# A change to a kernel

A Trainium2 kernel in raw Bass. Each change is traced through the code before it is run; then its result is given, and at the end why.

## The inputs

From the reference program:

~~~python
D_MODEL = 1024
BATCH = 1
SEQ = 1024
DEPTH = 1
DEC_BATCH = 8
DEC_SEQ = 4
PAST_LEN = 256
PAGE_SIZE = 128
HEAD_DIM = 64
W_FOX = D_MODEL // 4
W_NSA = D_MODEL // 4
W_HG = D_MODEL // 2
H_FOX = W_FOX // HEAD_DIM
H_NSA = W_NSA // HEAD_DIM
DK_HG = 128
DV_HG = 128
H_HG = W_HG // DV_HG
N_NSA_BRANCH_KV = 6
P_IN = 3 * W_FOX + H_FOX + W_NSA + N_NSA_BRANCH_KV * HEAD_DIM + 3 * H_NSA + 2 * H_HG * DK_HG + 2 * W_HG
Q_BLOCK = 128
FOX_FGATE_BIAS = 4.0
CMP_LEN = 32
CMP_STRIDE = 16
CMP_HIDDEN = 128
SLC_LEN = 64
SLC_TOPN = 16
N_LOCAL_FORCED = 2
WINDOW = 512
N_BUCKETS = 32
MAX_DIST = 128
HG_CHUNK = 64
N_EXPERTS = 16
N_GROUPS = 4
E_PER_GROUP = N_EXPERTS // N_GROUPS
TOPK = 2
D_EXPERT = 256
ALPHA = (2 * DEPTH) ** 0.25
BETA = (8 * DEPTH) ** -0.25
EPS = 1e-5
NEG = -1e30
BIG = 1e30
TINY = 1e-30
F32 = jnp.float32
kernel_name = 'hybrid_fox_nsa_hgrn2_grouped_moe_step'
~~~

The reference program's inputs, by name, type and shape:

~~~text
x_prompt: float32 [1, 1024, 1024]
x_sample: float32 [8, 4, 1024]
cache_fox_kv: float32 [1, 20, 128, 2, 4, 64]
cache_fox_logf: float32 [1, 20, 128, 4]
cache_nsa_kv: float32 [1, 20, 128, 4, 64]
state_nsa_win: float32 [1, 8, 256, 2, 64]
state_hgrn: float32 [1, 8, 4, 128, 128]
page_table: int32 [8, 2]
ln_in_g: float32 [1024]
ln_in_b: float32 [1024]
w_in: float32 [1, 1024, 3472]
b_in: float32 [1, 3472]
hg_lb_logits: float32 [1, 512]
hg_norm_g: float32 [1, 128]
nsa_cmp_w1: float32 [1, 2, 32, 64, 128]
nsa_cmp_w2: float32 [1, 2, 128, 64]
nsa_cmp_pe: float32 [1, 2, 32, 64]
rel_bias_table: float32 [32, 4]
w_out: float32 [1, 1024, 1024]
ln1_g: float32 [1, 1024]
ln1_b: float32 [1, 1024]
router_w: float32 [1024, 16]
router_bias: float32 [16]
exp_w1: float32 [1, 16, 1024, 256]
exp_w3: float32 [1, 16, 1024, 256]
exp_w2: float32 [1, 16, 256, 1024]
ln2_g: float32 [1, 1024]
ln2_b: float32 [1, 1024]
~~~

## The kernel

This version passes the check below. Parts that the changes do not touch are left out, as marked.

~~~python
import math
from contextlib import ExitStack
import numpy as np
import concourse.bass as bass
from concourse import mybir
F32 = mybir.dt.float32
I32 = mybir.dt.int32
ALU = mybir.AluOpType
ACT = mybir.ActivationFunctionType
AXX = mybir.AxisListType.X
P = 128
D = 1024
NC = D // P
SEQ = 1024
DB, DS = 8, 4
NS = DB * DS
NTOK = SEQ + NS
NT = 9
# ... lines 19 to 23 left out
NE, FE = 16, 256
HR = 64
HALVES = NE + (2 * NTOK - NE) // HR
SEG = HALVES // 4
TILES = HALVES // 2
SLOTS = HALVES * HR
# ... lines 30 to 47 left out
ROUTED = (range(0, 4), range(4, 6), range(6, 9))
SERVED = (0, 1, 2, 3, 4, 5, 6, 8, 7)
FIRST = 17
SK = PAST + NS
SKC = SK + NCMPS
def rows(t):
    return P if t < 8 else NS
def bucket(n):
    return n if n < 16 else min(31, 16 + int(np.float32(math.log(n / 16)) / math.log(8) * 16 + 1e-6))
CONST = {}
def shape_constants():
    parts, at = [], 0
# ... lines 60 to 74 left out
    q_of, bk = i // 32, i % 32
# ... lines 76 to 97 left out
    put("iota", np.tile(np.arange(P) * 1.0, (P, 1)))
    tokens = np.arange(NT)[None, :] * P + i[:, None]
    put("token_id", np.tile(np.where(tokens < NTOK, tokens, 0), (1, 2)))
# ... lines 101 to 109 left out
    own = np.concatenate([lv[:HR, 1:, :HR], lv[HR:, 1:, HR:]])
# ... lines 111 to 124 left out
        self.sems, self.count, self.at = {}, {}, {}
# ... lines 126 to 136 left out
class Engine:
    def __init__(self, ev, e, name):
        self.ev, self.e, self.name, self.jobs = ev, e, name, {}
    def stage(self, name):
        self.key = f"{name}_by_{self.name}"
    def at(self, event):
        key, n = self.ev.known[event] if self.ev.known else ("counting", 1)
        return self.ev.sem(key), n
    def own(self):
        return self.ev.sem(self.last), self.ev.count[self.last]
    def done(self, *events):
        self.last = self.key
        return self.ev.add(self.key, 1, events)
    def moved(self, key, event=None):
        return self.ev.add(key, 16, [event or key])
# ... lines 152 to 165 left out
    def drained(self, ring, *events):
        return self.done(("drained", ring, self.jobs[ring]), *events)
# ... lines 168 to 171 left out
def program(nc, ctx, I, O_, known):
    ev = Events(nc, ctx, known)
    arena = ctx.enter_context(nc.sbuf_tensor("arena", [P, 53200], F32))
    banks = {r: [ctx.enter_context(nc.psum_tensor(f"{r}{n}", [P, 512], F32))[:, :] for n in range(4)] for r in ("vec", "act")}
# ... lines 176 to 198 left out
    C = {n: consts[:, a:a + w] for n, (a, w) in CONST.items()}
    ident, ones = C["ident"], C["ones"]
    ln_g, ln_b = z.take(D), z.take(D)
    eps_col, eps_out, spare = z.take(1), z.take(1), z.take(2)
    stats, mv, rstd = z.take(NT * 12, NT), z.take(NT * 2, NT), z.take(NT)
# ... lines 204 to 219 left out
    W = [z.take(4096, NC) for _ in range(2)]
# ... lines 221 to 240 left out
    own = z.take(8 * HR, 8)
# ... lines 242 to 272 left out
    X = z.take(NT * D, NT)
# ... lines 274 to 284 left out
    x1T = z.take(NC * NTOK, NC)
# ... lines 286 to 288 left out
    rbias, rw = zr.take(NE), zr.take(NC * 32, NC)
# ... lines 290 to 299 left out
    c12, s12 = zr.take(2 * NT, 2), zr.take(2 * NT, 2)
    s_int, ek_int, change_int = zr.take(2 * NT, 2, dt=I32), zr.take(HALVES, dt=I32), zr.take(HALVES, dt=I32)
    row_of, tile_of, row_token = zr.take(2 * NT), zr.take(2 * NT), zr.take(TILES, dt=I32)
    row_int, tile_int = zr.take(2 * NT, dt=I32), zr.take(2 * NT, dt=I32)
    zi, zx = Zone(z.at), Zone(z.at)
    in_row, in_tile = zi.take(2 * NT * HR, 2 * NT), zi.take(2 * NT * HALVES, 2 * NT)
# ... lines 306 to 311 left out
    in_place, ordered = zx.take(8 * P, 8), zx.take(8 * 40, 8, 5)
# ... lines 313 to 320 left out
    pair = [pairs[n % 3] if n < 5 else spent[n - 5] if n < 7 else [X[:, 2 * (n - 7) + m, :] for m in range(2)] for n in range(NT)]
# ... lines 322 to 324 left out
    ysb = [zy.take(D, 2) for _ in range(2)]
# ... lines 326 to 375 left out
    row_halves = slice(0, HR), slice(HR, P)
# ... lines 377 to 379 left out
    msem = {n: ctx.enter_context(nc.semaphore(f"moe_{n}")) for n in
            ("x0_loaded", "x1_loaded", "gu0_a_loaded", "gu1_a_loaded", "gu2_a_loaded", "gu3_a_loaded", "gu0_b_loaded", "gu1_b_loaded", "gu2_b_loaded", "gu3_b_loaded", "gu_half", "d0_loaded", "d1_loaded", "d2_loaded", "d3_loaded", "xt_filled", "xt_by_act", "xt_by_vec", "gu_filled", "exp_done",
             "silu_steps", "hidden_done", "ht_filled", "ht_done", "dn_filled", "y_left", "y_right", "y0_stored", "y1_stored")}
    x1_rows = nc.dram_tensor("x1_rows", (NTOK, D), F32, kind="Internal").ap()
    y_rows = nc.dram_tensor("y_rows", (SLOTS, D), F32, kind="Internal").ap()
# ... lines 385 to 394 left out
        for dst, src in ((Wgu[:, slot, chunks, 0:FE], I["exp_w1"]), (Wgu[:, slot, chunks, FE:], I["exp_w3"])):
# ... lines 396 to 400 left out
    def _(e):
        E = Engine(ev, e, "sync")
# ... lines 403 to 414 left out
        def load_w(k):
            if k >= 2:
                e.wait_ge(*E.at(("w_in used", k - 2)))
            dst = W_nkvg if k == 6 else W[k % 2]
# ... lines 419 to 438 left out
        e.wait_ge(*E.at("strips stored"))
# ... lines 440 to 450 left out
        e.wait_ge(*E.at(("states stored", H - 1)))
        e.wait_ge(*E.at("strips spread"))
        def load_strips(h):
            at = strip_rows.offset + h * P * STRIPW
            e.dma_start(strip_s[h % 2], bass.AP(strip_rows.tensor, at + 127, [[STRIPW - 1, P], [1, 1024]])).then_inc(*E.moved(f"strip{h % 2}_in", ("strips", h)))
        def load_local_strips(h):
            at = strip_rows.offset + h * P * STRIPW
            e.dma_start(strip_w[h % 2], bass.AP(strip_rows.tensor, at + SLCW + 127, [[STRIPW - 1, P], [1, 640]])).then_inc(*E.moved(f"strip{h % 2}_in", ("strips", h)))
# ... lines 459 to 476 left out
        e.wait_ge(*E.at("decay rows"))
        e.dma_start(decay_rows, tmp9.rearrange("p t n -> p (t n)")[0:8 * H, 0:P]).then_inc(*E.moved("decay_out", "decay rows stored"))
        e.wait_ge(*E.at("decay rows stored"))
# ... lines 480 to 483 left out
        e.wait_ge(*E.at("VC ready"))
# ... lines 485 to 492 left out
        def load_wo(half, chunks):
            cols, name = slice(half * 512, half * 512 + 512), f"wo{half}_in"
            if chunks.start < 4:
                e.dma_start(Wo[half][0:64, chunks, :], wo_rows[0][:, chunks, cols]).then_inc(*E.moved(name))
                e.dma_start(Wo[half][64:128, chunks, :], wo_rows[1][:, chunks, cols]).then_inc(*E.moved(name))
            else:
                e.dma_start(Wo[half][:, chunks, :], wo_rows[2][:, chunks.start - 4:chunks.stop - 4, cols]).then_inc(*E.moved(name))
        load_wo(0, slice(0, 4))
        load_wo(0, slice(4, 8))
        e.dma_start(rw[:, :, 0:NE], I["router_w"].rearrange("(c p) n -> p c n", p=P)).then_inc(*E.moved("router_in"))
        e.dma_start(rbias, bcast(I["router_bias"], NE)).then_inc(*E.moved("router_in"))
        e.dma_start(ln_g, bcast(I["ln1_g"][0], D)).then_inc(*E.moved("ln1_in"))
        e.dma_start(ln_b, bcast(I["ln1_b"][0], D)).then_inc(*E.moved("ln1_in"))
# ... lines 506 to 517 left out
        def load_residual(t):
            e.dma_start(X[:rows(t), t, :], x_spill[:rows(t), t * D:(t + 1) * D]).then_inc(*E.moved(f"xres{t}_in"))
# ... lines 520 to 534 left out
        e.wait_ge(*E.at("x1 normalised"))
        e.dma_start(ln_g, bcast(I["ln2_g"][0], D)).then_inc(*E.moved("ln2_in"))
        e.dma_start(ln_b, bcast(I["ln2_b"][0], D)).then_inc(*E.moved("ln2_in"))
# ... lines 538 to 548 left out
        def next_gate_up(j, p):
            first, second = ((stream, expert_at(stream, j), fresh_at(stream, j)) for stream in (p, 2 + p))
            for part, read in enumerate(("gu_half", "gu_filled")):
# ... lines 552 to 559 left out
        next_gate_up(1, 0)
        next_gate_up(1, 1)
        next_down(1, 0)
        with e.Fori(2, SEG) as j:
            next_gate_up(j, 0)
            next_down(j - 1, 1)
# ... lines 566 to 572 stand in the diff
        e.wait_ge(*E.at("y_out"))
    @block.tensor
    def _(e):
        E = Engine(ev, e, "tensor")
        E.banks = banks
        mm = e.matmul
# ... lines 579 to 637 left out
        def level_products(h, l):
# ... lines 639 to 643 left out
            for c in range(8):
                if l == 0:
                    half, o = c % 2 * HR, c // 2 * HR
# ... lines 647 to 680 left out
        for n, piece in enumerate(pieces_of(0)):
            if n < 3:
                e.wait_ge(*E.at(("xT ready", n)))
# ... lines 684 to 926 left out
        def project_out(t, half, between=None):
# ... lines 928 to 969 left out
        def sample_biases():
            e.wait_ge(*E.at("sample operands"))
# ... lines 972 to 979 left out
            mm(bk[:, 2 * P:SK], LFn, C["s_negtri"], start=False, stop=True).then_inc(*E.filled("vec"))
            e.wait_ge(*E.free("vec"))
            bk = E.bank("vec")
            mm(bk[:, 0:SKC], TX, C["s_onehot"], start=True, stop=True).then_inc(*E.filled("vec"))
            e.wait_ge(*E.free("vec"))
            bk = E.bank("vec")
            mm(bk[:, 0:12], C["s_sel"][:NS, :], GT[:NS, 8, :], start=True, stop=True).then_inc(*E.filled("vec"))
        def sample_scores():
            e.wait_ge(*E.at("sample keys"))
# ... lines 989 to 1014 left out
        def turn_sample_probs():
            for k in range(4):
                e.wait_ge(*E.at(("sample probs", k)))
# ... lines 1018 to 1026 left out
        def sample_values():
            e.wait_ge(*E.at("sample PT"))
# ... lines 1029 to 1053 left out
        def turn_sample_sums():
            e.wait_ge(*E.at("sample sums"))
# ... lines 1056 to 1063 left out
        def turn_x1(t):
            e.wait_ge(*E.at(("x1", t)))
            r = rows(t)
            for half in range(2):
# ... lines 1068 to 1070 left out
                for c in range(4):
                    last = e.transpose(bk[:, c * P:c * P + r], X[:r, t, (4 * half + c) * P:(4 * half + c + 1) * P], ident[:r, :r])
                last.then_inc(*E.filled(ring, ("x1 read", t)))
        def route_logits(g):
            tiles = ROUTED[g]
            a, n = tiles[0] * P, sum(rows(t) for t in tiles)
            e.wait_ge(*E.at(("x1T by act", g)))
            e.wait_ge(*E.at(("x1T by vec", g)))
# ... lines 1079 to 1081 left out
            bk = E.bank("act")
            for c in range(NC):
                o = slice(32 * (c % 4), 32 * (c % 4) + 32)
                last = mm(bk[o, 0:n], rw[:, c, :], x1T[:, c, a:a + n], start=c < 4, stop=c >= 4)
            last.then_inc(*E.filled("act"))
        def late_logits(tiles, bk):
# ... lines 1088 to 1097 stand in the diff
            e.wait_ge(*E.free("act"))
            bk = E.bank("act")
            for n, t in enumerate(ROUTED[g]):
                last = mm(bk[:rows(t), n * NE:(n + 1) * NE], parts[:, n * P:n * P + rows(t)], C["logit_sum"], start=True, stop=True)
            last.then_inc(*E.filled("act"))
        for t in range(7):
# ... lines 1104 to 1106 left out
            if t == 6:
                sum_logits(0)
                for x in ROUTED[1]:
# ... lines 1110 to 1122 left out
            if t == 5:
                for x in ROUTED[0]:
                    turn_x1(x)
            if t == 6:
                sum_logits(1)
        project_samples()
        project_out(7, 0)
        turn_x1(6)
        project_out(7, 1)
        turn_x1(8)
        ahead = E.jobs["act"] + 2
        e.wait_ge(*E.at(("drained", "act", ahead - len(banks["act"]))))
        late_logits((6, 8), banks["act"][ahead % len(banks["act"])])
# ... lines 1136 to 1142 stand in the diff
        n = NT * NE
        mm(bk[:, 0:n], C["before"], rm.rearrange("p t n -> p (t n)"), start=True, stop=False)
        mm(bk[:, 0:n], ones, csum[:, 0:NT, :].rearrange("p t n -> p (t n)"), start=False, stop=True)
        mm(bk[:, n:n + NE], ones, csum[:, NT, :], start=True, stop=True).then_inc(*E.filled("vec"))
# ... lines 1147 to 1154 stand in the diff
        n = TILES * 8
        mm(order_bank[:, 0:n], C["before"], in_turn.rearrange("p k t -> p (k t)"), start=True, stop=False)
        mm(order_bank[:, 0:n], ones, before_it.rearrange("p k t -> p (k t)"), start=False, stop=True)
        mm(order_bank[:, n:n + TILES], ones, upto[:, :, 7], start=True, stop=True).then_inc(*E.done("turns summed"))
        def turn_rows(k, b, buffer):
            e.wait_ge(msem[f"x{b}_loaded"], 8 * k - 8 * b + 16)
# ... lines 1161 to 1163 left out
            for c in range(NC):
                for half, r in enumerate(row_halves):
                    last = e.transpose(xt_bank[half][:, c * HR:(c + 1) * HR], xg[buffer][r, c, :], ident[r, r])
                    if c == NC - 1:
                        last.then_inc(msem["xt_filled"], 1)
        def turn_hidden(k, b):
            e.wait_ge(msem["hidden_done"], k + 2)
            e.wait_ge(msem["ht_done"], k + 1)
            if k == 0:
                e.wait_ge(*E.at("order ready"))
# ... lines 1174 to 1225 left out
    def _(e):
        E = Engine(ev, e, "scalar")
        E.banks = banks
        act = e.activation
        def roots(g):
            r = rstd[:, GROUPS[g][0]:GROUPS[g][-1] + 1]
            e.wait_ge(*E.at(("variances", "ln0", g)))
            act(r, r, ACT.Sqrt).then_inc(*E.done(("rstd", "ln0", g)))
        def turned(g, rings=("vec", "act")):
            a, n = GROUPS[g][0] * P, sum(rows(t) for t in GROUPS[g])
            for c in range(NC):
# ... lines 1237 to 1239 left out
                if ring in rings:
                    e.wait_ge(*E.full(ring))
                    bk = E.job(ring)
                    act(xT[:, c, a:a + n], bk[:, 0:n], ACT.Identity, bias=lncol[:, 1, c:c + 1], scale=lncol[:, 0, c:c + 1]).then_inc(*E.drained(ring, ("xT ready", g)))
        def transposed(dst, tag, tiles=range(NT)):
            for t in tiles:
# ... lines 1246 to 1248 left out
                e.copy(dst[:, 4:8, t * P:t * P + r], bk.rearrange("p (c n) -> p c n", c=4)[:, :, 0:r]).then_inc(*E.drained("act", tag))
        E.stage("ln0")
        e.wait_ge(*E.at(("eps", 0)))
        act(rstd[:, 0:1], eps_col, ACT.Sqrt).then_inc(*E.done("root table"))
        roots(0)
        for a in range(0, STRIPW, 512):
# ... lines 1255 to 1257 left out
            act(strip_tmp[0:H, a:a + n], bk[0:H, 0:n], ACT.Identity, scale=-1.0).then_inc(*E.drained("act", "strip rows"))
# ... lines 1259 to 1263 left out
        def projected(k, m, third):
# ... lines 1265 to 1267 left out
            if k < H:
                dst = (HQs, HZ, HY)[m][k % 2]
                act(dst[:, a:a + n], bk[:, 0:n], ACT.Identity, bias=bcol[:, 4 * m + k:4 * m + k + 1]).then_inc(*E.drained("act", ("projected", k, m)))
# ... lines 1271 to 1276 left out
            last.then_inc(*E.drained("act", "QT ready"))
        def softplus(h):
# ... lines 1279 to 1281 left out
            act(ke, ke, ACT.Exp, scale=-1.0).then_inc(*E.done())
# ... lines 1283 to 1365 left out
        act(GT, tmp9[:, :, 4:16], ACT.Exp, scale=-1.0).then_inc(*E.done("gate exps"))
        e.wait_ge(*E.own())
        act(LF, LF, ACT.Exp, scale=-1.0).then_inc(*E.done())
        e.wait_ge(*E.own())
        act(LF, LF, ACT.Ln, bias=1.0).then_inc(*E.done("fox softplus"))
        e.wait_ge(*E.at(("w_in used", 6)))
        e.wait_ge(*E.at("QT ready"))
# ... lines 1373 to 1375 left out
        def gelu_exp(kv):
            u = gu[:, kv * HALF_GELU:(kv + 1) * HALF_GELU]
            e.wait_ge(*E.at(("gelu inner", kv)))
            act(u, u, ACT.Exp, scale=-1.5957691216057308).then_inc(*E.done(("gelu exp", kv)))
        def compressed_keys():
# ... lines 1381 to 1383 left out
            e.copy(KCs[64:128, :], bk[64:128, NCMP:HALF_GELU]).then_inc(*E.drained("act", "KC ready"))
# ... lines 1385 to 1387 left out
        def sums(d):
            h, i, _ = PAIRS[d]
            e.wait_ge(*E.full("summed"))
            bk = E.job("summed")
            e.copy(QT[:, h, i * P:(i + 1) * P], bk[:, 0:P]).then_inc(*E.done(("sums copied", d)))
        for it in range(n + 3):
# ... lines 1394 to 1399 left out
            if 0 <= d < n:
                h, i, kinds = PAIRS[d]
                for blocks in turned_blocks(i, kinds):
                    for half in range(2):
# ... lines 1404 to 1408 left out
                        for dst, src, events in turned_copies(d, blocks):
                            ins = e.copy(dst[:, :, q], bk[src[0], src[1] * 64:src[2] * 64].rearrange("p (c n) -> p c n", n=64))
                            ins.then_inc(*(E.drained("turned", *(events if half else ())) if src[2] == len(blocks) else E.done(*(events if half else ()))))
            if it >= 4 and it % 2 == 0:
                sums(it - 3)
            if it < n:
                h, i, kinds = PAIRS[it]
                for j, kind in enumerate(kinds):
                    _, L, _ = unit_keys(kind, i)
                    e.wait_ge(*E.at(("scores", it, j)))
                    s, sm_ = score_tiles(it)[j][:, 0:L], small[:, it % 4]
                    act(s, s, ACT.Exp, scale=-1.0, bias=sm_[:, least(i, kind, j):least(i, kind, j) + 1], accum_out=sm_[:, j:j + 1]).then_inc(*E.done(("exps", it)))
        E.stage("p5")
        def rstd_of(tag, t):
            r = rstd[:rows(t), t:t + 1]
            e.wait_ge(*E.at(("variance", tag, t)))
            act(r, r, ACT.Ln).then_inc(*E.done())
            e.wait_ge(*E.own())
            act(r, r, ACT.Exp, scale=-0.5).then_inc(*E.done(("rstd", tag, t)))
# ... lines 1428 to 1437 left out
        def sample_exps():
            for k in range(4):
                e.wait_ge(*E.at(("sample scores", k)))
                x = Ss[k][:, 0:(SK if k < 3 else NCMPS)]
                act(x, x, ACT.Exp, bias=sm[:, k:k + 1], accum_out=ss[:, k:k + 1]).then_inc(*E.done(("sample exp", k)))
        def sample_probs_turned():
            for k in range(4):
# ... lines 1445 to 1449 left out
                else:
                    e.copy(PTs[k][:NCMPS, 0, 0:P], bk[:NCMPS, 0:P]).then_inc(*E.drained("act", "sample PT"))
        def logit_parts(g):
            n = sum(rows(t) for t in ROUTED[g])
            e.wait_ge(*E.full("act"))
            bk = E.job("act")
            e.copy(parts[:, 0:n], bk[:, 0:n]).then_inc(*E.drained("act", ("logit parts", g)))
# ... lines 1457 to 1467 left out
        def deviation_of(t):
            e.wait_ge(*E.at(("variance", "ln1", t)))
            act(rstd[:rows(t), t:t + 1], rstd[:rows(t), t:t + 1], ACT.Sqrt).then_inc(*E.done(("deviation", "ln1", t)))
        for t in SERVED[:-1]:
# ... lines 1472 to 1478 left out
            if t == 5:
                transposed(x1T, ("x1T by act", 0), ROUTED[0])
            if t == 6:
                logit_parts(0)
                router_exp(0)
                transposed(x1T, ("x1T by act", 1), ROUTED[1])
                logit_parts(1)
                router_exp(1)
            rstd_of("ln1", t)
            if t == 8:
                transposed(x1T, ("x1T by act", 6), [6])
                act(spare[:, 0:1], eps_col, ACT.Sqrt).then_inc(*E.done())
        deviation_of(7)
# ... lines 1492 to 1498 stand in the diff
            if after(k, 2):
                e.wait_ge(msem["gu_filled"], k - 1)
            e.copy(xgT[b][:, :, 0:HR], xt_bank[0].rearrange("p (c n) -> p c n", c=NC)).then_inc(msem["xt_by_act"], 1)
        def gate_exp(k, b):
            e.wait_ge(msem["gu_filled"], k + 1)
            if after(k, 1):
                e.wait_ge(msem["hidden_done"], k)
            act(eb[b], gu_bank[b][:, 0:FE], ACT.Exp, scale=-1.0).then_inc(msem["exp_done"], 1)
        def hidden_turned(k, b):
            e.wait_ge(msem["ht_filled"], k + 1)
            for half, r in enumerate(row_halves):
                last = e.copy(hT[b][:, :, r], ht_bank[half].rearrange("p (c n) -> p c n", c=2))
            last.then_inc(msem["ht_done"], 1)
        e.wait_ge(*E.at("row tokens"))
# ... lines 1513 to 1515 left out
        def deviation(n):
            r = P if n < 8 else NS
            e.wait_ge(*E.at(("variance", "ln2", n)))
            act(rstd[:r, n:n + 1], mv[:r, n, 1:2], ACT.Sqrt, bias=eps_out[:r]).then_inc(*E.done(("deviation", n)))
        def first_weighed(n):
            r, weight = (P, order_c[:, 0, n:n + 1]) if n < 8 else (NS, c12[:NS, 0, n:n + 1])
            e.wait_ge(*E.at(("gathered", n)))
            act(pair[n][0][:r], pair[n][0][:r], ACT.Copy, scale=weight).then_inc(*E.done(("first weighed", n)))
        def two_tiles(i):
            for b in range(2):
# ... lines 1526 to 1528 left out
                if isinstance(k, int) and k >= FIRST + 3:
                    deviation(k - FIRST - 3)
                gate_exp(k, 1 - b)
                if isinstance(k, int) and k >= FIRST + 2:
                    first_weighed(k - FIRST - 2)
        two_tiles(0)
        with e.Fori(1, FIRST // 2 + 1) as i:
            two_tiles(i)
        for i in range(FIRST // 2 + 1, TILES // 2 - 1):
            two_tiles(i)
        hidden_turned(TILES - 2, 0)
        deviation(TILES - FIRST - 4)
        gate_exp(TILES - 1, 1)
# ... lines 1542 to 1550 stand in the diff
        E.banks = banks
        tt, ts, stt, cp = e.tensor_tensor, e.tensor_scalar, e.scalar_tensor_tensor, e.tensor_copy
        def transposed(dst, tag, tiles=range(NT)):
            for t in tiles:
                r = rows(t)
                e.wait_ge(*E.full("vec"))
                bk = E.job("vec")
                cp(dst[:, 0:4, t * P:t * P + r], bk.rearrange("p (c n) -> p c n", c=4)[:, :, 0:r]).then_inc(*E.drained("vec", tag))
# ... lines 1559 to 1561 left out
        e.memset(mv, 1.0).then_inc(*E.done())
        for g, tiles in enumerate(GROUPS):
            for t in tiles:
                r = rows(t)
                e.wait_ge(*E.at(f"x{t}_in"))
                for half in range(2):
                    e.bn_stats(stats[:r, t, 6 * half:6 * half + 6], X1[:r, t, 512 * half:512 * half + 512]).then_inc(*E.done())
            e.wait_ge(*E.own())
            for t in tiles:
                r = rows(t)
                e.bn_aggr(mv[:r, t, :], stats[:r, t, :]).then_inc(*E.done())
# ... lines 1573 to 1576 left out
            ts(r, mv[:, tiles[0]:tiles[-1] + 1, 1], EPS, None, ALU.add).then_inc(*E.done(("variances", "ln0", g)))
            e.wait_ge(*E.at(("rstd", "ln0", g)))
            e.reciprocal(r, r).then_inc(*E.done())
            e.wait_ge(*E.own())
            for t in tiles:
                x, r = X1[:rows(t), t, :], rows(t)
                ts(x, x, mv[:r, t, 0:1], rstd[:r, t:t + 1], ALU.subtract, ALU.mult).then_inc(*E.done(("x normal", t)))
        e.wait_ge(*E.at("ln_in"))
        def gain_and_shift(g):
            e.wait_ge(*E.at(("x transposed pe", g)))
            for t in GROUPS[g]:
                x, r = X1[:rows(t), t, :], rows(t)
                tt(x, x, ln_g[:r], ALU.mult).then_inc(*E.done())
                e.wait_ge(*E.own())
                tt(x, x, ln_b[:r], ALU.add).then_inc(*E.done(("x scaled", t)))
# ... lines 1592 to 1613 left out
        ts(bcolq[:, 0, :], bcolq[:, 0, :], HD ** -0.5, None, ALU.mult).then_inc(*E.done("bcolq ready"))
# ... lines 1615 to 1617 left out
        for h in range(H):
# ... lines 1619 to 1623 left out
            stt(lev[0], hz, 0.0, ke, ALU.min, ALU.subtract).then_inc(*E.done())
            e.wait_ge(*E.own())
            tt(hk, lev[0], hz, ALU.subtract).then_inc(*E.done(("g-z", h)))
            e.tensor_tensor_scan(hb, reset, lev[0], 0.0, ALU.mult, ALU.add).then_inc(*E.done(("b", h)))
            if h == 0:
                e.memset(AT[HR:, :, 0:HR], 0.0).then_inc(*E.done())
            if h:
                e.wait_ge(*E.at(("own placed", h - 1)))
# ... lines 1632 to 1635 left out
            for n, c, a in ((P, 8, 0), (DS, DB, SEQ)):
# ... lines 1637 to 1639 left out
                tt(v[0], ends, v[1], ALU.subtract).then_inc(*E.done(("bl-b", h)))
# ... lines 1641 to 1664 left out
            for l in range(9):
                if l < 7:
# ... lines 1667 to 1669 left out
                    tt(lv[:, :, 0, :], refs(l), b[:, :, 0, :], ALU.subtract).then_inc(*E.done())
                    tt(lv[:, :, 1, :], b[:, :, 1, :], refs(l), ALU.subtract).then_inc(*E.done(("diff", h, l)))
                if l == 1:
                    b_h = b_v[:, h * P:(h + 1) * P].unsqueeze(1)
                    for g in range(2):
                        e.wait_ge(*E.full("vec"))
                        bk = E.job("vec")
                        tt(V[:, 4 * g:4 * g + 4, :], bk.rearrange("p (c n) -> p c n", c=4), b_h.to_broadcast([P, 4, P]), ALU.add).then_inc(*E.drained("vec"))
# ... lines 1678 to 1772 left out
        for src, dst in ((nkvg, tmp9[:, 0:8, :]), (nkvg8[:NS].rearrange("p (a n) -> p a n", a=1), tmp9[:NS, 8:9, :])):
# ... lines 1774 to 1895 left out
        for it in range(n + 3):
# ... lines 1897 to 1951 left out
        def sample_scores():
            e.wait_ge(*E.own())
            for k in range(4):
                w = SK if k < 3 else NCMPS
                bias = f_bias if k == 0 else s_bias[:, 0:SK] if k < 3 else s_bias[:, SK:SKC]
# ... lines 1957 to 2007 left out
        def add_sample_residual():
# ... lines 2009 to 2011 left out
            for g in range(4):
                x = X[:NS, 8, 256 * g:256 * g + 256]
                stt(x, x, ALPHA, bk[32 * g:32 * g + 32, 0:256], ALU.mult, ALU.add).then_inc(*(E.done() if g < 3 else E.drained("vec")))
            e.wait_ge(*E.own())
            for half in range(2):
                e.bn_stats(stats[:NS, 8, 6 * half:6 * half + 6], X[:NS, 8, 512 * half:512 * half + 512]).then_inc(*E.done())
        def normalise_tile(tag, t, name, eps):
            x, r = X[:rows(t), t, :], rows(t)
            e.wait_ge(*E.own())
            e.bn_aggr(mv[:r, t, :], stats[:r, t, :]).then_inc(*E.done())
            e.wait_ge(*E.own())
            ts(rstd[:r, t:t + 1], mv[:r, t, 1:2], eps, None, ALU.add).then_inc(*E.done(("variance", tag, t)))
            e.wait_ge(*E.at(f"{tag}_in"))
            stt(x, x, mv[:r, t, 0:1], ln_g[:r], ALU.subtract, ALU.mult).then_inc(*E.done())
            e.wait_ge(*E.own())
            if t == 7:
                transposed(x1T, ("x1T by vec", 8), [8])
                e.wait_ge(*E.at(("deviation", tag, t)))
                e.reciprocal(rstd[:, 7:8], rstd[:, 7:8]).then_inc(*E.done())
                e.wait_ge(*E.own())
            else:
                e.wait_ge(*E.at(("rstd", tag, t)))
            stt(x, x, rstd[:r, t:t + 1], ln_b[:r], ALU.mult, ALU.add).then_inc(*E.done((name, t)))
        def step(ins, *ev_):
            ins.then_inc(*E.done(*ev_))
            e.wait_ge(*E.own())
# ... lines 2038 to 2044 left out
        def route(tiles):
# ... lines 2046 to 2048 left out
            e.wait_ge(*E.at(("router exp", ROUTED.index(tiles))))
# ... lines 2050 to 2076 left out
        for t in SERVED:
            if t == 3:
                e.memset(rs, 0.0).then_inc(*E.done())
                e.memset(rw[:, :, NE:], 0.0).then_inc(*E.done("router zeros"))
# ... lines 2081 to 2114 left out
        bk = E.job("vec")
# ... lines 2116 to 2121 left out
        starts4 = C["iota"][:, 0:HALVES].rearrange("p (g j) -> p g j", g=4)[:, :, 0]
        first = [P, 4, NE]
        step(tt(rcmp[:, 0:4], cum.unsqueeze(1).to_broadcast(first), starts4.unsqueeze(2).to_broadcast(first), ALU.is_le))
        step(e.tensor_reduce(ek_first, rcmp[:, 0:4], AXX, ALU.add))
        step(ts(ek_first, ek_first, NE - 1.0, None, ALU.min))
        step(cp(ek_first_int, ek_first), "experts known")
        step(tt(cnt, cum, ntl, ALU.subtract))
        step(ts(cnt, cnt, float(HR), None, ALU.mult))
        tt(slot, bk[:, 0:NT * NE].rearrange("p (t n) -> p t n", n=NE), cnt.unsqueeze(1).to_broadcast(b3), ALU.add).then_inc(*E.drained("vec"))
        e.wait_ge(*E.own())
        for n, r in enumerate((r1, r2)):
            step(tt(rb, r, slot, ALU.mult))
            step(e.tensor_reduce(s12[:, n, :], rb, AXX, ALU.add))
        s18 = s12.rearrange("p n t -> p (n t)")
        i18 = s_int.rearrange("p n t -> p (n t)")
        step(cp(i18, s18))
# ... lines 2138 to 2155 stand in the diff
        step(ts(over_turn, tile_of, float(SEG), 1.0 - 2 * SEG, ALU.is_ge, ALU.mult))
        step(stt(turn, tile_of, 2.0, over_turn, ALU.mult, ALU.add))
        for limit, less in ((2 * SEG, 2 * SEG + 1), (3 * SEG, 2 * SEG - 1)):
            step(ts(over_turn, tile_of, float(limit), -float(less), ALU.is_ge, ALU.mult))
            step(tt(turn, turn, over_turn, ALU.add))
        step(tt(last_turn, turn[:, 0:8], turn[:, NT:NT + 8], ALU.max))
# ... lines 2162 to 2164 left out
        step(ts(over_turn, tile_of, 2.0 * SEG, float(HR), ALU.is_ge, ALU.mult))
        step(stt(over_turn, turn, float(P), over_turn, ALU.mult, ALU.add))
        step(tt(turn_slot, over_turn, row_of, ALU.add))
        step(cp(i18, turn_slot))
        slots = turn_slot.rearrange("p (n t) -> p n t", n=2)
        w = [P, TILES, 8]
        step(tt(in_turn, C["iota"][:, 0:TILES].unsqueeze(2).to_broadcast(w), last_turn.unsqueeze(1).to_broadcast(w), ALU.is_equal))
# ... lines 2172 to 2180 left out
        def rows_turned(k, b):
# ... lines 2182 to 2184 left out
            cp(xgT[b][:, :, HR:], xt_bank[1].rearrange("p (c n) -> p c n", c=NC)).then_inc(msem["xt_by_vec"], 1)
        def silu(k, b):
# ... lines 2187 to 2190 left out
            e.reciprocal(eb[b], eb[b]).then_inc(msem["silu_steps"], 1)
# ... lines 2192 to 2195 left out
        def output(k, b, buffer):
            rows_ = xg[buffer].rearrange("p c n -> p (c n)")
            if after(k, 2):
                e.wait_ge(msem[f"y{b}_stored"], 8 * k - 8 * b)
            for half, done in enumerate(("y_left", "y_right")):
                e.wait_ge(msem["dn_filled"], 2 * k + 1 + half)
                stt(ysb[b][:, half, :], rows_[:, half * 512:half * 512 + 512], ALPHA, dn_bank[half], ALU.mult, ALU.add).then_inc(msem[done], 1)
        def places():
            w = [P, TILES, 8]
            e.wait_ge(*E.at("turns summed"))
# ... lines 2206 to 2220 left out
                step(tt(ordered[:, :, v, :], C["iota"][:, 0:8].unsqueeze(1).to_broadcast(w), place_tile.unsqueeze(2).to_broadcast(w), ALU.is_equal))
# ... lines 2222 to 2226 left out
        def weighed_sum(n):
            r, a, b = operands(n)
            weight = order_c[:, 1, n:n + 1] if n < 8 else c12[:NS, 1, n:n + 1]
            e.wait_ge(*E.at(("gathered", n)))
            e.wait_ge(*E.at(("first weighed", n)))
            step(stt(b, b, weight, a, ALU.mult, ALU.add))
            for half in range(2):
                e.bn_stats(stats[:r, n, 6 * half:6 * half + 6], b[:, 512 * half:512 * half + 512]).then_inc(*E.done())
            e.wait_ge(*E.own())
            step(e.bn_aggr(mv[:r, n, :], stats[:r, n, :]), ("variance", "ln2", n))
        def norm(n):
            r, a, b = operands(n)
            if n == 0:
                e.wait_ge(*E.at("ln2_in"))
            step(stt(b, b, mv[:r, n, 0:1], ln_g[:r], ALU.subtract, ALU.mult))
            e.wait_ge(*E.at(("deviation", n)))
            step(e.reciprocal(rstd[:r, n:n + 1], rstd[:r, n:n + 1]))
            step(stt(b, b, rstd[:r, n:n + 1], ln_b[:r], ALU.mult, ALU.add), ("y normalised", n))
# ... lines 2245 to 2258 left out
        def two_tiles(i, odd):
            for b in range(2):
                k = 2 * i + 1 + b
                rows_turned(k + 1, b)
                if isinstance(k, int) and k >= FIRST + 3:
                    norm(k - FIRST - 3)
                silu(k, 1 - b)
                output(k - 1, b, 2 * odd + b)
                if isinstance(k, int) and k >= FIRST + 2:
                    weighed_sum(k - FIRST - 2)
        two_tiles(0, False)
        with e.Fori(0, FIRST // 4) as i:
            two_tiles(2 * i + 1, True)
            two_tiles(2 * i + 2, False)
        for i in range(FIRST // 2 + 1, TILES // 2 - 1):
            two_tiles(i, i % 2 == 1)
        norm(TILES - FIRST - 4)
        silu(TILES - 1, 1)
        output(TILES - 2, 0, 2)
# ... lines 2278 to 2286 stand in the diff
        tt = e.tensor_tensor
        e.dma_start(tab33[0:32, :], I["rel_bias_table"]).then_inc(*E.moved("tab_in"))
        e.dma_start(tab33[32:33, :], I["masked_row"]).then_inc(*E.moved("tab_in"))
        for t in range(NT):
            e.wait_ge(*E.at(("x scaled", t)))
            e.dma_start(x_spill[:rows(t), t * D:(t + 1) * D], X1[:rows(t), t, :]).then_inc(*E.moved("x_spill"))
        E.stage("hgrn")
        for h in range(H):
# ... lines 2295 to 2314 left out
            e.dma_start(O_["new_hgrn_p"][0, 0, h], Sall[:, 8, :]).then_inc(*E.moved("hgrn_out", ("states stored", h)))
            e.wait_ge(*E.at(("new states", h)))
            e.dma_start(O_["new_hgrn_s"][0, :, h].rearrange("b d v -> d b v"), VM).then_inc(*E.moved("hgrn_out", ("states stored", h)))
# ... lines 2318 to 2320 left out
        e.wait_ge(*E.at("fkv ready"))
        e.wait_ge(*E.at("nkvg ready"))
        e.wait_ge(*E.at("LF ready"))
# ... lines 2324 to 2335 left out
        def mask_diagonal(h, i):
            row = fox_rows[h % 2][i % 2][:, i * P:(i + 1) * P]
            tt(row, row, C["diagmask"], ALU.add).then_inc(*E.done(("diagonal masked", h, i)))
        for d, (h, i, kinds) in enumerate(PAIRS):
# ... lines 2340 to 2348 left out
            if kinds[0] == "fox" and i + 2 < 8:
# ... lines 2350 to 2352 left out
                e.tensor_copy(used, plain).then_inc(*E.done(("row restored", h, i)))
# ... lines 2354 to 2360 left out
        e.wait_ge(*E.at(("states stored", H - 1)))
        for x in (QS, QSall, QN, LFn, *(p[:, :, P:] for p in PTs)):
            e.memset(x, 0.0).then_inc(*E.done("sample zeros"))
        E.stage("moe")
        for t in SERVED:
            e.wait_ge(*E.at(("x1", t)))
            e.dma_start(x1_rows[t * P:t * P + rows(t)], X[:rows(t), t, :]).then_inc(*E.moved("x1_stored", "x1 stored"))
        def fetch(k):
            e.indirect_dma_start(xg[k % 4].rearrange("p c n -> p (c n)"), None, x1_rows,
                                 bass.IndirectOffsetOnAxis(ap=row_token[:, k % 2 * SEG + k // 2:k % 2 * SEG + k // 2 + 1], axis=0)).then_inc(msem[f"x{k % 2}_loaded"], 16)
        def store(k):
            e.wait_ge(msem["y_left"], k + 2)
            e.wait_ge(msem["y_right"], k + 2)
# ... lines 2374 to 2380 stand in the diff
                e.indirect_dma_start(pair[n][m][:r], None, y_rows[0:done], bass.IndirectOffsetOnAxis(ap=slots[:r, m, n:n + 1], axis=0)).then_inc(*E.moved(f"gather{n % 3}", ("gathered", n)))
# ... lines 2382 to 2387 stand in the diff
        fetch(1)
        for k in range(TILES):
            if k + 2 < TILES:
                e.wait_ge(msem["xt_filled"], 2 * k + 2)
                fetch(k + 2)
            if k >= FIRST + 4:
                scatter(k - FIRST - 4)
            if k == FIRST + 1:
                e.wait_ge(*E.at("order ready"))
            if k >= FIRST + 1:
                stored(k - 2)
                if k == TILES - 1:
                    e.wait_ge(msem["gu_filled"], TILES - 1)
# ... lines 2401 to 2417 stand in the diff
           ("new_hgrn_p", (1, 1, H, P, P)), ("new_fox_kv_s", (1, DB, DS, 2, H, HD)), ("new_fox_logf_s", (1, DB, DS, H)),
           ("new_nsa_kv_s", (1, DB, DS, 4, HD)), ("new_nsa_win_s", (1, DB, PAST, 2, HD)), ("new_hgrn_s", (1, DB, H, P, P))]
def kernel(**inputs):
    import concourse.bacc as bacc
    from concourse.bass_utils import run_bass_kernel_spmd
    arrays = {n: np.ascontiguousarray(a) for n, a in inputs.items() if n != "hg_lb_logits"}
# ... lines 2424 to 2433 left out
~~~

## The check

Each version is built for the chip and then run in the instruction-level simulator with its race detector on. The run must end, and the outputs must be finite and agree with the reference within bounds. A version can fail by a data race, a semaphore race, a deadlock, NaN or inf, wrong values, a read of memory that it has not written, or a refusal by the build. The simulator fills memory that was never written with NaN and refuses most reads of bytes that still belong to an earlier tile. The race detector takes semaphore waits and drains, with what follows from them, as order. Queue order serves between TensorE's matmuls and transposes, except in the row-tile case below; on another engine it does not order a compute instruction's write after an earlier compute instruction's read, whatever the distance. It also counts as data races, when nothing orders them, two engines on one PSUM bank and 32-partition quadrant, reads included; two matmuls from different row tiles of one tiling mode into one bank and quadrant; and two Pool instructions in which different Q7 cores both read or both write the same 16 partitions, the cores being counted from each operand's start partition. A wait on an engine's compute instruction covers its earlier compute instructions. Most reads of SBUF or PSUM bytes last written under another tensor's name are refused, padding included.

## Change 1, to the kernel above

~~~diff
--- before.py
+++ after.py
@@ -566,7 +566,12 @@
             next_gate_up(j, 1)
             next_down(j, 0)
         next_down(SEG - 1, 1)
-        e.wait_ge(*E.at(("y normalised", 8)))
+        for k in (TILES - 2, TILES - 1):
+            for half, ready in enumerate(("y_left", "y_right")):
+                e.wait_ge(msem[ready], k + 2)
+                e.dma_start(y_rows[k * P:(k + 1) * P, half * 512:half * 512 + 512], ysb[k % 2][:, half, :]).then_inc(*E.moved(f"y_last{k % 2}", ("y stored", k)))
+        e.wait_ge(*E.at("sample left"))
+        e.wait_ge(*E.at("sample right"))
         e.dma_start(O_["y_sample"].rearrange("b t d -> (b t) d"), pair[8][1][:NS]).then_inc(*E.moved("y_out"))
         for n in range(5, 8):
             e.wait_ge(*E.at(("rows out", n)))
@@ -1088,10 +1093,10 @@
             for t in tiles:
                 e.wait_ge(*E.at(("x1T by act", t)))
                 e.wait_ge(*E.at(("x1T by vec", t)))
-                a, n = (t - ROUTED[2][0]) * P, rows(t)
+                n = ROUTED[2].index(t)
                 for c in range(NC):
-                    o = slice(32 * (c % 4), 32 * (c % 4) + 32)
-                    last = mm(bk[o, a:a + n], rw[:, c, :], x1T[:, c, t * P:t * P + n], start=c < 4, stop=c >= 4)
+                    for a in range(0, rows(t), 32):
+                        last = mm(bk[a:a + 32, n * NE:(n + 1) * NE], x1T[:, c, t * P + a:t * P + a + 32], rw[:, c, 0:NE], start=c == 0, stop=c == NC - 1)
             return last
         def sum_logits(g):
             e.wait_ge(*E.at(("logit parts", g)))
@@ -1136,7 +1141,6 @@
         turn_x1(7)
         e.wait_ge(*E.free("act"))
         late_logits((7,), E.bank("act")).then_inc(*E.filled("act"))
-        sum_logits(2)
         e.wait_ge(*E.at("choices"))
         e.wait_ge(*E.free("vec"))
         bk = E.bank("vec")
@@ -1147,8 +1151,10 @@
         e.wait_ge(*E.free("vec"))
         bk = E.bank("vec")
         for x in range(2 * NT):
-            e.wait_ge(*E.at(("rows placed", x // NT)))
-            last = mm(bk[0:HR, 0:HALVES], in_row[:, x, :], in_tile[:, x, :], start=x == 0, stop=x == 2 * NT - 1)
+            e.wait_ge(*E.at(("rows marked", x // NT)))
+            e.wait_ge(*E.at(("tokens marked", x // NT)))
+            for half, r in enumerate(row_halves):
+                last = mm(bk[r, 0:TILES], in_row[:, x, :], in_tile[:, x, half * TILES:(half + 1) * TILES], start=x == 0, stop=x == 2 * NT - 1)
         last.then_inc(*E.filled("vec"))
         e.wait_ge(*E.emptied("act"))
         e.wait_ge(*E.at("turns counted"))
@@ -1492,7 +1498,6 @@
         act(spare[:, 1:2], eps_col, ACT.Exp).then_inc(*E.done())
         transposed(x1T, ("x1T by act", 8), [8])
         transposed(x1T, ("x1T by act", 7), [7])
-        logit_parts(2)
         router_exp(2)
         def rows_turned(k, b):
             e.wait_ge(msem["xt_filled"], 2 * k + 1)
@@ -1542,9 +1547,18 @@
         first_weighed(TILES - FIRST - 3)
         hidden_turned(TILES - 1, 1)
         deviation(TILES - FIRST - 3)
-        for n in range(TILES - FIRST - 2, NT):
-            first_weighed(n)
-            deviation(n)
+        first_weighed(TILES - FIRST - 2)
+        deviation(TILES - FIRST - 2)
+        a, b = (x[:NS] for x in pair[NT - 1])
+        first_weighed(TILES - FIRST - 1)
+        first_weighed(NT - 1)
+        act(b, b, ACT.Copy, scale=c12[:NS, 1, NT - 1:NT]).then_inc(*E.done("sample weighed"))
+        deviation(TILES - FIRST - 1)
+        first_weighed(TILES - FIRST)
+        deviation(NT - 1)
+        e.wait_ge(*E.at("sample shift"))
+        act(b[:, 0:512], b[:, 0:512], ACT.Identity, bias=spare[:NS, 0:1], scale=rstd[:NS, NT - 1:NT]).then_inc(*E.done("sample scaled"))
+        deviation(TILES - FIRST)
     @block.vector
     def _(e):
         E = Engine(ev, e, "vector")
@@ -2138,18 +2152,13 @@
         for dst, whole, op, by in ((tile_of, tile_int, ALU.logical_shift_right, 6), (row_of, row_int, ALU.bitwise_and, HR - 1)):
             step(ts(whole, i18, by, None, op))
             step(cp(dst, whole))
-        for n in range(2):
-            x = slice(n * NT, (n + 1) * NT)
-            for dst, width, at in ((in_tile, HALVES, tile_of), (in_row, HR, row_of)):
-                w = [P, NT, width]
-                step(tt(dst[:, x], C["iota"][:, 0:width].unsqueeze(1).to_broadcast(w), at[:, x].unsqueeze(2).to_broadcast(w), ALU.is_equal))
-                if dst is in_tile:
-                    step(tt(dst[:, x], dst[:, x], C["token_id"][:, x].unsqueeze(2).to_broadcast(w), ALU.mult))
-            E.ev.at[("rows placed", n)] = (E.key, E.ev.count[E.key])
+        for dst, width, at, mark in ((in_tile, HALVES, tile_of, "tiles marked"), (in_row, HR, row_of, "rows marked")):
+            for n in range(2):
+                x, w = slice(n * NT, (n + 1) * NT), [P, NT, width]
+                step(tt(dst[:, x], C["iota"][:, 0:width].unsqueeze(1).to_broadcast(w), at[:, x].unsqueeze(2).to_broadcast(w), ALU.is_equal), (mark, n))
         e.wait_ge(*E.full("vec"))
         bk = E.job("vec")
-        cp(row_token[0:HR], bk[0:HR, 0:TILES]).then_inc(*E.done())
-        cp(row_token[HR:P], bk[0:HR, TILES:HALVES]).then_inc(*E.drained("vec", "row tokens"))
+        cp(row_token, bk[:, 0:TILES]).then_inc(*E.drained("vec", "row tokens"))
         e.wait_ge(*E.own())
         for n in ("hidden_done", "ht_done", "y_left", "y_right"):
             e.sem_inc(msem[n], 1)
@@ -2278,9 +2287,23 @@
         weighed_sum(TILES - FIRST - 3)
         output(TILES - 1, 1, 3)
         norm(TILES - FIRST - 3)
-        for n in range(TILES - FIRST - 2, NT):
+        for n in (TILES - FIRST - 2, TILES - FIRST - 1):
             weighed_sum(n)
             norm(n)
+        n = NT - 1
+        b = pair[n][1][:NS]
+        e.wait_ge(*E.at("sample summed"))
+        for half in range(2):
+            e.bn_stats(stats[:NS, n, 6 * half:6 * half + 6], b[:, 512 * half:512 * half + 512]).then_inc(*E.done())
+        e.wait_ge(*E.own())
+        step(e.bn_aggr(mv[:NS, n, :], stats[:NS, n, :]), ("variance", "ln2", n))
+        weighed_sum(TILES - FIRST)
+        e.wait_ge(*E.at(("deviation", n)))
+        step(e.reciprocal(rstd[:NS, n:n + 1], rstd[:NS, n:n + 1]))
+        step(stt(spare[:NS, 0:1], mv[:NS, n, 0:1], -1.0, rstd[:NS, n:n + 1], ALU.mult, ALU.mult), "sample shift")
+        norm(TILES - FIRST)
+        step(stt(b[:, 512:], b[:, 512:], mv[:NS, n, 0:1], ln_g[:NS, 512:], ALU.subtract, ALU.mult))
+        step(stt(b[:, 512:], b[:, 512:], rstd[:NS, n:n + 1], ln_b[:NS, 512:], ALU.mult, ALU.add), "sample right")
     @block.gpsimd
     def _(e):
         E = Engine(ev, e, "gpsimd")
@@ -2374,7 +2397,10 @@
             e.dma_start(y_rows[k * P:(k + 1) * P].rearrange("p (c n) -> p c n", c=2), ysb[k % 2]).then_inc(msem[f"y{k % 2}_stored"], 16)
         def stored(k):
             for m in (k - 1, k):
-                e.wait_ge(msem[f"y{m % 2}_stored"], 16 * (m // 2 + 1))
+                if m >= TILES - 2:
+                    e.wait_ge(*E.at(("y stored", m)))
+                else:
+                    e.wait_ge(msem[f"y{m % 2}_stored"], 16 * (m // 2 + 1))
         def gather(n, r, slots):
             done = min(FIRST + n, TILES) * P
             for m in range(2):
@@ -2382,6 +2408,10 @@
         def scatter(n):
             e.wait_ge(*E.at(("y normalised", n)))
             e.indirect_dma_start(O_["y_prompt"][0], bass.IndirectOffsetOnAxis(ap=order_int[:, 0, n:n + 1], axis=0), pair[n][1], None).then_inc(*E.moved(f"scatter{n % 3}", ("rows out", n)))
+        for n in range(2):
+            x, w = slice(n * NT, (n + 1) * NT), [P, NT, HALVES]
+            e.wait_ge(*E.at(("tiles marked", n)))
+            tt(in_tile[:, x], in_tile[:, x], C["token_id"][:, x].unsqueeze(2).to_broadcast(w), ALU.mult).then_inc(*E.done(("tokens marked", n)))
         e.wait_ge(*E.at("row tokens"))
         e.wait_ge(*E.at("x1 stored"))
         fetch(0)
@@ -2401,17 +2431,25 @@
                 elif k >= FIRST + 4:
                     e.wait_ge(*E.at(("rows out", k - FIRST - 4)))
                 gather(k - FIRST - 1, P, order_int[:, 1:3])
-            if k:
+            if 1 <= k < TILES - 1:
                 store(k - 1)
         scatter(TILES - FIRST - 4)
-        store(TILES - 1)
         stored(TILES - 2)
         gather(TILES - FIRST - 1, P, order_int[:, 1:3])
         stored(TILES - 1)
+        gather(NT - 1, NS, s_int)
         gather(TILES - FIRST, P, order_int[:, 1:3])
-        gather(NT - 1, NS, s_int)
-        for n in range(TILES - FIRST - 3, NT - 1):
-            scatter(n)
+        scatter(TILES - FIRST - 3)
+        scatter(TILES - FIRST - 2)
+        a, b = (x[:NS] for x in pair[NT - 1])
+        e.wait_ge(*E.at("sample weighed"))
+        tt(b, a, b, ALU.add).then_inc(*E.done("sample summed"))
+        scatter(TILES - FIRST - 1)
+        e.wait_ge(*E.at("sample scaled"))
+        tt(b[:, 0:512], b[:, 0:512], ln_g[:NS, 0:512], ALU.mult).then_inc(*E.done())
+        e.wait_ge(*E.own())
+        tt(b[:, 0:512], b[:, 0:512], ln_b[:NS, 0:512], ALU.add).then_inc(*E.done("sample left"))
+        scatter(TILES - FIRST)
     return dict(ev.at)
 OUTPUTS = [("y_prompt", (1, SEQ, D)), ("y_sample", (DB, DS, D)), ("new_fox_kv_p", (1, 1, SEQ, 2, H, HD)),
            ("new_fox_logf_p", (1, 1, SEQ, H)), ("new_nsa_kv_p", (1, 1, SEQ, 4, HD)), ("new_nsa_win_p", (1, 1, WIN, 2, HD)),
~~~

### Trace

1. Hunks in order, with NTOK=1056, HALVES=48, SEG=12, TILES=24, FIRST=17, NT=9.
 - sync: `y_rows` stores of tiles 22 and 23 from `ysb`, new keys `y_last0/1`, waits "sample left/right".
 - `late_logits`: operands exchanged, output `bk[a:a+32, n*16:(n+1)*16]` in an act bank; `sum_logits(2)` and `logit_parts(2)` go.
 - row-token matmul: two outputs `bk[r, 0:24]`; new events.
 - scalar tail: sample weighing, then the left-half affine using `spare`.
 - vector: marks only, one `row_token` copy; sample statistics and right half.
 - gpsimd: token multiply, stores up to 21, reordered gathers and scatters, sample sum, left-half gain and shift.

2. Stores. `output(k)` increments `y_left` and `y_right` once each, on top of `e.sem_inc(msem[n], 1)`, so tile 22 gives 24 and tile 23 gives 25. Sync waits `k + 2`, which is 24 and 25. Each `y_last` key gets two moves, so its event value is 32. The only wait value on it is the full total, so partial counts of one transfer cannot stand in for the other.

3. Do gpsimd's remaining stores feed every `y0/y1_stored` wait? `1 <= k < TILES - 1` stores 0 (at k=1), 10 (at k=11) and 21 (at k=22). `output(22)` waits 176 and `output(23)` waits 184-8=176. Each semaphore has 11 stores, or 176. `stored(21)` waits 176 on both; `stored(22)` takes tile 21 from 176 and tile 22 from the event. The counts meet.

4. Could a gather read rows being stored? `gather(5)` covers 22 tiles, `gather(6)` 23, `gather(7)` and `gather(8)` 24. Tile 22 is waited for before `gather(6)`, tile 23 before the last two. While `gather(6)` runs, sync writes only from row 23*128 on. No overlap.

5. `store(23)` used to stand before `gather(6)`; does its absence expose the target `spent[1]`? The new wait follows `output(22)`, and vector runs `silu(TILES - 1, 1)` before it; that depends on the exponential of gate-up 23. All gate-up matmuls are therefore complete, but `output(23)` need not be. The lines defining `spent` are left out, so an alias with tile 23's `xg` or down operands cannot be excluded; nothing printed shows one.

6. `gather(8)` and `gather(5)` share `gather2`. Can an increment of 8 help meet the wait for 5? The printed waits do not put completion of 5 before issue of 8, before or after the change: `stored(23)` follows only `weighed_sum(4)`. The skill's DMA page warns about two transfers in flight on one semaphore. The diff only exchanges 8 with 7, leaving the relation of 5 and 8 as it was in a version the detector accepted. It remains a small hazard. For 7, the earlier user of `gather1` is 4, which vector waited for before `output(23)`.

7. `late_logits`. K=128, M=32, N=16; outputs start at 0, 32, 64, 96, legal column tiles. For tile 6, c=0 starts all four quadrants, c=4 accumulates, c=7 ends. Tile 8 has only a=0, columns 32:48, x1T columns 1024:1056, the end of the tensor. Its start clears written bits of quadrant 0, not tile 6's finished data, as the Trainium skill's PSUM page states. Tile 7 later uses columns 16:32 in the same way. No group is open when another starts in its quadrant.

8. Do rings still pair? Tensor fills act for turns 6, 8, 7 and then the logits. Scalar drains 6, 8, 7, then `router_exp(2)`. One fill and one job were removed together. `sum_logits` placed tile t at `bk[:rows(t), n*NE:(n+1)*NE]`; the new output has that same layout. The body of `router_exp` is left out, but it served that layout.

9. Row tokens. For x=0, half 0 writes partitions 0:64 and half 1 writes 64:128; each starts at x=0, continues at x=9 and stops at x=17. They occupy quadrants 0-1 and 2-3, so the interleaved groups do not clear each other. The halves use in_tile columns 0:24 and 24:48, exactly the former two copies. All of `bk[:, 0:24]` is written before `cp(row_token, ...)`.

10. Who orders the in-place token multiply? Vector marks tiles n and increments; gpsimd waits ("tiles marked", n), multiplies SBUF by SBUF, and increments ("tokens marked", n). Tensor waits that and ("rows marked", n). Later reuse of the zone by vector follows its `full("vec")` wait, hence the matmul and the multiply. Both Pool instructions start at partition 0, on disjoint columns, so cores do not cross.

11. Sample sum. Scalar's `first_weighed(8)` waits for both gathers and scales a; next it scales b by `c12[:,1,8]`. Waiting "sample weighed" covers both. Pool computes b=a+b, equal to the old `b*weight+a`. Vector waits "sample summed" before bn_stats and waits on its own before bn_aggr.

12. `spare[:NS,0:1]`: scalar wrote it early as a table warm-up. Vector rewrites it after ("deviation", 8), a later scalar instruction, so that write is ordered. It holds -mean*rstd. The preceding reciprocal is a `step`, hence waited on. Scalar reads both after "sample shift", giving b*rstd-mean*rstd on columns 0:512. Pool then multiplies by ln_g, waits its own increment and adds ln_b. `ln2_in` reached Pool through vector's "y normalised" events.

13. Right half: vector computes (b-mean)*ln_g, then *rstd+ln_b on 512:1024, disjoint from the left. Vector's bn_stats read of the left precedes "sample shift", so scalar's overwrite is ordered. Sync waits both halves before the output DMA.

14. Does the tail form a cycle? Scalar: first 5, deviation 5, first 6, first 8, weighed, deviation 6, first 7, deviation 8, shift wait, scaled, deviation 7. Vector: sum and norm 5, sum and norm 6, summed wait, variance 8, sum 7, deviation 8, shift, norm 7, right. Pool: all gathers, scatter 4, 5, sum, scatter 6, left, scatter 7. Pool's sum needs norms 4 and 5 and weighed, all earlier. Vector's shift needs first 7, placed before deviation 8. Scalar's shift wait needs nothing after it; norm 7 then gets deviation 7. Sync's stores precede its sample waits, so gathers are fed. No cycle.

15. New semaphore keys are `y_last0`, `y_last1` and possibly `moe_by_gpsimd`; the full count cannot be formed from the printed lines. Scatter keys: 4 and 7 share `scatter1`, and sync's ("rows out", 7) waits for the total.

16. The riskiest new access is the left half of b passing from Pool to vector to scalar to Pool. It is closed by `e.wait_ge(*E.at("sample summed"))`, `e.wait_ge(*E.at("sample shift"))` and `e.wait_ge(*E.at("sample scaled"))`. No certain fault was found. Residual risks are the earlier `gather(6)` into the unseen `spent[1]`, the shared `gather2`, and the semaphore total. The forecast is a pass.

Verdict before the run: it passes the check (chance of passing: 82 in 100).

### Result

The version failed with a semaphore race.

~~~text
SemaphoreRace: Pool (I-13825) increments semaphore 219:gather2 from 64 to 80 and is not ordered after Activation (I-10259)'s wait for it >= 64, which can be met by Pool (I-13805) (incremented it to 48), Pool (I-13808) (incremented it to 64) and also by Pool (I-13808) (incremented it to 64) and this update: on hardware the wait may pass after either.
~~~

## Trying a fix

Step 6 found it: 64 on `gather2` is gather 5's total, awaited by Activation; Pool's 64 to 80 is the first half of `gather(NT - 1, NS, s_int)`. Pool must await gather 5 before that issue, which needs no new semaphore. The other printed sharers are ordered, or awaited only at their total.

~~~diff
--- before.py
+++ after.py
@@ -2438,4 +2438,5 @@
         gather(TILES - FIRST - 1, P, order_int[:, 1:3])
         stored(TILES - 1)
+        e.wait_ge(*E.at(("gathered", TILES - FIRST - 2)))
         gather(NT - 1, NS, s_int)
         gather(TILES - FIRST, P, order_int[:, 1:3])
~~~

`TILES - FIRST - 2` is 5, so Pool waits for 64 on `gather2` before gather 8 can add to it; both later increments then follow those that Activation and vector count. Gather 5 is already issued, so no cycle arises, and no count or space changes. The remaining risk is a fault hidden behind this one, such as an alias of the unseen `spent[1]`. A pass is likely. Chance of passing: 88 in 100.

The patched version passed the check.

The patched version passed, which confirms that this wait closes the race; it was not run on a chip. It cures the fault by putting gather 5's completion before gather 8's issue, as before the change. Gathers 5 and 8 can no longer overlap. "Pool must await gather 5" is too strong: a semaphore of gather 8's own would also keep its increments out of that wait.

## Why change 1 failed

An increment that a wait does not count, but that could stand in for one it counts, must follow the wait or the increments it counts. Before the change, `store(23)` followed gather 5 on Pool, and `stored(TILES - 1)` preceded gather 8. Here the waits for `store(22)` and `store(23)`, later DMAs of Pool's queue, also covered gather 5. The change moved the stores of tiles 22 and 23 to sync, so the waits for them no longer cover gather 5, and nothing else puts gather 8 after gather 5's increments or after Activation's wait for 64.

A chip can be harmed: the Trainium skill's DMA page says that the 16 engines finish independently, so increments of gather 8 from early engines can fill the count for a late engine of gather 5, and Activation can then read rows that have not landed. This was not run on a chip.

The trace in hindsight. Step 6 went wrong. It asked the right question about `gather(8)` and `gather(5)`, then claimed that the waits do not order them "before or after the change". For that it looked only at `weighed_sum(4)`, which `stored(23)` follows through vector, and at the order of gathers 7 and 8. It assumed, unchecked, that the old `stored(22)` and `stored(23)` said nothing about gather 5. The diff shows `if k:` / `store(k - 1)` after `gather(k - FIRST - 1, ...)`. Step 2 had recorded the stores moving to sync, and step 3 had found tile 21 the last one on Pool; neither asked what else those completions covered.

Step 6 also leaned on the earlier version's pass by saying that the diff leaves the relation of 5 and 8 as it was, which is false, since the diff takes the two stores off Pool. Step 16 ranked the hazard as residual. The `spent[1]` suspicion and the semaphore total also apply to the patched version, which adds no semaphore and passed; neither was shown to be a fault.

To carry over. When a DMA moves to another engine's queue, list the waits on its completion and check which earlier instructions of the old queue they covered, above all DMAs that share a semaphore with a later one. Where that order is still needed, restore it, or give the later DMA a semaphore of its own if only the count was at risk.
